# A change to a kernel

A Trainium2 kernel in raw Bass. Each change is traced through the code before it is run; then its result is given, and at the end why.

## The inputs

From the reference program:

~~~python
D_MODEL = 2048
BATCH = 1
SEQ = 512
DEPTH = 1
DEC_BATCH = 1
DEC_SEQ = 32
PAST_LEN = 256
CHUNK = 64
EPS = 1e-6
GDN_HEADS = D_MODEL // 256
GDN_DK = 128
GDN_DV = 128
GDN_QK = GDN_HEADS * GDN_DK
GDN_VW = GDN_HEADS * GDN_DV
CONV_WIDTH = 4
CONV_DIM = 2 * GDN_QK + GDN_VW
ATT_HEADS = D_MODEL // 256
ATT_HD = 128
ATT_W = ATT_HEADS * ATT_HD
BAND_PREV = 8
BAND = (BAND_PREV + 1) * CHUNK
REL_CLIP = 128
N_REL = 2 * REL_CLIP + 1
IN_DIM = CONV_DIM + GDN_VW + 2 * GDN_HEADS + 4 * ATT_W + 2 * D_MODEL
kernel_name = 'hybrid_stream_gdn_bandattn_step'
_drawn_inputs = setup_inputs
def setup_inputs(seed: int = 0) -> dict:
    key = jax.random.key(seed)
    ks = jax.random.split(key, 24)
    f32 = jnp.float32
    n_cached = min(BAND_PREV * CHUNK, PAST_LEN)
    nrm = lambda k, shape, s: jax.random.normal(k, shape, f32) * s
    dt = jnp.exp(jax.random.uniform(ks[12], (DEPTH, GDN_HEADS), f32, np.log(1e-3), np.log(1e-1)))
    return {
        'x_prompt': nrm(ks[0], (BATCH, SEQ, D_MODEL), 1.0),
        'x_sample': nrm(ks[1], (DEC_BATCH, DEC_SEQ, D_MODEL), 1.0),
        'c_prompt': nrm(ks[2], (BATCH, D_MODEL), 1.0),
        'c_sample': nrm(ks[3], (DEC_BATCH, D_MODEL), 1.0),
        'state_conv': nrm(ks[4], (DEPTH, DEC_BATCH, CONV_WIDTH - 1, CONV_DIM), 1.0),
        'state_delta': nrm(ks[5], (DEPTH, DEC_BATCH, GDN_HEADS, GDN_DK, GDN_DV), 0.1),
        'cache_k': nrm(ks[6], (DEPTH, DEC_BATCH, n_cached, ATT_HEADS, ATT_HD), 1.0),
        'cache_v': nrm(ks[7], (DEPTH, DEC_BATCH, n_cached, ATT_HEADS, ATT_HD), 1.0),
        'norm_w': 1.0 + nrm(ks[8], (DEPTH, D_MODEL), 0.02),
        'ada_w': nrm(ks[9], (DEPTH, D_MODEL, 3 * D_MODEL), 0.5 * D_MODEL ** -0.5),
        'ada_b': nrm(ks[10], (DEPTH, 3 * D_MODEL), 0.02),
        'w_in': nrm(ks[11], (DEPTH, D_MODEL, IN_DIM), D_MODEL ** -0.5),
        'conv_w': nrm(ks[13], (DEPTH, CONV_WIDTH, CONV_DIM), 0.5),
        'gdn_a_log': jnp.log(jax.random.uniform(ks[14], (DEPTH, GDN_HEADS), f32, 1.0, 16.0)),
        'gdn_dt_bias': dt + jnp.log(-jnp.expm1(-dt)),
        'gdn_norm_w': 1.0 + nrm(ks[15], (DEPTH, GDN_DV), 0.02),
        'q_norm_w': 1.0 + nrm(ks[16], (DEPTH, ATT_HD), 0.02),
        'k_norm_w': 1.0 + nrm(ks[17], (DEPTH, ATT_HD), 0.02),
        'rel_bias': nrm(ks[18], (DEPTH, ATT_HEADS, N_REL), 0.3),
        'w_proj_a': nrm(ks[19], (DEPTH, GDN_VW, D_MODEL), GDN_VW ** -0.5),
        'w_proj_b': nrm(ks[20], (DEPTH, ATT_W, D_MODEL), ATT_W ** -0.5),
        'w_out': nrm(ks[21], (DEPTH, D_MODEL, D_MODEL), D_MODEL ** -0.5),
    }
def setup_inputs(seed=0):
    import zlib
    import numpy as np
    out = dict(_drawn_inputs(seed))
    spreads = {}
    factors = {'cache_k': 7.454,
     'cache_v': 5.854,
     'gdn_norm_w': 8.0,
     'q_norm_w': 8.0,
     'k_norm_w': 2.886,
     'rel_bias': 8.0}
    for name, (base, spread) in spreads.items():
        noise = np.random.default_rng([zlib.crc32(name.encode()), seed]).standard_normal(out[name].shape)
        drawn = base * np.exp(spread * noise) if base else spread * noise
        out[name] = __import__('jax').numpy.asarray(drawn.astype(out[name].dtype))
    for name, factor in factors.items():
        out[name] = (out[name] * factor).astype(out[name].dtype)
    return out
~~~

## The kernel

This version passes the check below. Parts that the changes do not touch are left out, as marked.

~~~python
from contextlib import ExitStack
import numpy as np
import concourse.bass as bass
from concourse import mybir
F32 = mybir.dt.float32
F32R = mybir.dt.float32r
ACT = mybir.ActivationFunctionType
ALU = mybir.AluOpType
AX = mybir.AxisListType
P = 128
D = 2048
NP = 512
NS = 32
N = NP + NS
HALF = N // 2
KT = D // P
HEADS = 8
NT = NP // P
CH = 64
NCH = NP // CH
EPS = 1e-6
QK = HEADS * P
COL_BA = 4 * QK
COL_B = COL_BA + 2 * HEADS
# ... lines 25 to 30 stand in the diff
PAST = 256
MASKED = -1e30
INV = 184
# ... lines 34 to 38 left out
def constants():
# ... lines 40 to 50 left out
        size = 2 ** level
        out[LEVEL2 + n] = (r // size == c // size) & (r // (size // 2) != c // (size // 2)) & (r > c)
    out[ROWS_A] = (r < CH) & (c >= 0)
# ... lines 54 to 62 stand in the diff
bz bnat_ps bnat bsq x_b y_b bk_y bkw bqn cache_load ct_ps ct bias_load bias btr_ps btr
qk sadd smax pexp pn pt_ps pt pv ob gb_z gb_e sgb k_out v_out cs_ps cs_sb cs_out
o_hi o_lo m_e m_sig mrg_a mrg m_hi m_lo f_g f_ps f_sb x_tail0 x_tail1 y_out0 y_out1
""".split()
class Link:
# ... lines 68 to 73 left out
    def loop(self, i, first, per):
        self.start, self.extra, self.per = self.n, (i - first) * per, per
    def end(self, times):
        assert self.n - self.start == self.per, (self.n - self.start, self.per)
        self.n, self.extra = self.start + self.per * times, 0
def again(h):
    return not (isinstance(h, int) and h == 0)
def is_last(j):
    return isinstance(j, int) and j == KT - 1
def hybrid_layer(nc, io):
    ctx = ExitStack()
    with ctx:
        def sb(name, shape, dt=F32, where=ctx):
            return where.enter_context(nc.sbuf_tensor(name, shape, dt))
# ... lines 88 to 94 stand in the diff
        Hl = sb("Hl", [P, KT, N], F32R)
        Of = sb("Of", [P, KT, N])
        raw = sb("raw", [P, RING, SLOT])
        whi = sb("whi", [P, RING, SLOT], F32R)
        wlo = sb("wlo", [P, RING, SLOT], F32R)
        eye = sb("eye", [P, P])
# ... lines 101 to 106 stand in the diff
        qnw_col = vecT[:, 0, 113:114]
        state_cols = vecT[:, 1, 0:72].rearrange("p (i b) -> p b i", i=3)
        adab_cols = vecT[:, 1, 72:120]
        NG = HEADS * (NT + 1)
        gsz = [P, HEADS, NT + 1]
        beta, gg, Gc, eG, egl = (sb(n, gsz) for n in ("beta", "gg", "Gc", "eG", "egl"))
        glb = sb("glb", [P, 2, HEADS, NT + 1])
        cs = sb("cs", [P, 6, 24])
        masks = ExitStack()
        con = sb("con", [P, NCONST, P], where=masks)
        begin = ExitStack()
# ... lines 118 to 124 stand in the diff
        ce = sb("ce", [P, 2 * KT], where=begin)
        xs = sb("xs", [P, 8], where=begin)
        hA = sb("hA", [P, KT, 2], where=begin)
        wba = sb("wba", [P, KT, 16], where=begin)
        wbs = sb("wbs", [P, 32 * KT + P - 32], F32R, where=begin)
        baT = sb("baT", [32, N], where=begin)
        bar = sb("bar", [P, NT + 1, 32], where=begin)
        bax = sb("bax", [P, 2 * HEADS, NT + 1], where=begin)
        dtb = sb("dtb", [P, 2, HEADS], where=begin)
        gt = [sb(f"gt{i}", gsz, where=begin) for i in range(6)]
        begin.close()
# ... lines 136 to 140 left out
        eT = sb("eT", [P, N + 3], where=heads)
# ... lines 142 to 162 left out
        sm = sb("sm", [P, 2, 4], where=heads)
        heads.close()
        bq, bk = q_nat, k_nat
# ... lines 166 to 172 stand in the diff
        masks.close()
        late = ExitStack()
        Oh = sb("Oh", [P, KT, N], F32R, where=late)
# ... lines 176 to 179 left out
        last = ExitStack()
        fo = sb("fo", [P, 2, N], where=last)
        xr = sb("xr", [P, 2, NT + 1, P], where=last)
        yo = sb("yo", [P, 2, NT + 1, P], where=last)
        last.close()
        w_in = io["w_in"].rearrange("o d n -> (o d) n")
        ada_w = io["ada_w"].rearrange("o d n -> (o d) n")
        wpa = io["w_proj_a"].rearrange("o d n -> (o d) n")
        wpb = io["w_proj_b"].rearrange("o d n -> (o d) n")
        w_out = io["w_out"].rearrange("o d n -> (o d) n")
# ... lines 190 to 200 left out
        def blocks_of(w, row0, col0, count=4):
            return w[row0:row0 + count * P, bass.ds(col0, P)].rearrange("(a p) n -> p a n", p=P)
        def split4(ap):
            return ap.rearrange("p (a n) -> p a n", a=4)
# ... lines 205 to 219 left out
            return cols.unsqueeze(2).to_broadcast([cols.shape[0], cols.shape[1], P])
        block = ctx.enter_context(nc.Block())
        SL_HEAD = 8 * KT
# ... lines 223 to 235 stand in the diff
            for c in range(2):
                for k in range(KT):
                    ada_slot(c, k, D * (1 - c))
            with sp.Fori(0, 3) as i:
                for half in range(2):
# ... lines 241 to 276 stand in the diff
            link(dve.tensor_scalar(t, t, -0.5, 1.5, ALU.mult, ALU.add))
            link(dve.tensor_tensor(y, y, t, ALU.mult))
        def run_head(steps, h, place):
# ... lines 280 to 285 left out
        def run_tail(steps, place):
            for at, step in steps:
                if at == place + GRID:
                    step(HEADS - 1)
        @block.scalar
        def _(act):
            link = Link(act, s["act_link"])
            act.add_instruction(mybir.InstLoadActFuncSet(name=nc.get_next_instruction_name(), act_func_set_id=EXP_LN_SET, engine=mybir.EngineType.Activation))
            def a_evac(i):
                def go(h):
                    pair = i % 2
                    act.wait_ge(s["used"], h * 32 + (SL_HEAD + 4 * (i + 1)))
                    if not again(h):
                        act.wait_ge(s["zeroed"], 1)
# ... lines 300 to 305 left out
                    act.copy(cin[:, 3 + NP:6 + NP], state_cols[:, h + 8 * i, :]).then_inc(s["cin_ready"], 1)
                return go
            def a_exp(i):
                def go(h):
# ... lines 310 to 312 left out
                    act.activation(eT[:, :], cacc[:, :], ACT.Exp, scale=-1.0).then_inc(s["exp_a"], 1)
                return go
            def evac_nat(ps_sem, sb_sem, dst, count, bank_a):
                def go(h):
                    act.wait_ge(s[ps_sem], h * 3 + count)
                    act.copy(dst[:, 0:NT, :], tiles(bank_a))
                    act.copy(dst[0:NS, NT, :], ps[0:NS, bank_a + 1, 0:P]).then_inc(s[sb_sem], 1)
# ... lines 320 to 331 left out
            def a_lnexp(x_sem, y_sem, lo, n):
# ... lines 333 to 337 left out
            def a_trev(dst, n):
                def go(h):
                    act.wait_ge(s["tr_a"], h * 4 + (1, 3, 4)[n])
                    if n < 2:
                        act.copy(dst[:, 0:NP], bank(G1))
                        act.copy(dst[:, NP:N], ps[:, G2, 0:NS]).then_inc(s["tra_act"], 1)
                    else:
                        act.copy(qgw[:, CH:CH + 4 * 256].rearrange("p (t n) -> p t n", n=256)[:, :, 0:P], tiles(G1))
                        act.copy(qgw[:, NCH * P + NS:NCH * P + 2 * NS], ps[:, G2, 0:NS]).then_inc(s["tra_act"], 1)
# ... lines 347 to 367 left out
            def a_o(n):
                def go(h):
# ... lines 370 to 372 left out
                    else:
                        c = n - 1
                        r0 = CH * (c % 2)
# ... lines 376 to 432 left out
            def b_exp(i):
                def go(h):
                    rows = P if i < NT else NS
# ... lines 436 to 440 left out
            def b_pt(i):
                def go(h):
# ... lines 443 to 447 left out
                    if i < NT:
                        n = (i + 1) * P
                        act.copy(PT[:, 0:n], ps[:, A2, 0:n]).then_inc(s["pt"], 1)
                    else:
                        act.copy(PT[:, 0:2 * NS], ps[:, A2, 0:2 * NS])
                        act.copy(PT[0:NS, 2 * NS:3 * NS], ps[0:NS, A2, 2 * NS:3 * NS]).then_inc(s["pt"], 1)
                return go
            def head_loads(h):
                if not again(h):
                    act.dma_start(kwb[:, :], bass.AP(io["k_norm_w"].tensor, io["k_norm_w"].offset, [[0, P], [1, P]])).then_inc(s["row_load"], 16)
# ... lines 458 to 464 left out
                rows = relx[h, :]
                act.dma_start(Bp[:, :], bass.AP(rows.tensor, rows.offset, [[1, P], [1, 2 * P]])).then_inc(s["bias_load"], 16)
# ... lines 467 to 493 left out
            act.dma_start(con[:, :, :], io["con"]).then_inc(s["c_load"], 16)
            act.dma_start(eye[:, :], io["con"][:, IDENT, :]).then_inc(s["c_load"], 16)
            act.dma_start(vrow[0:96, 0, :], io["conv_w"].rearrange("o i (b c) -> (o i b) c", c=P)).then_inc(s["c_load"], 16)
            act.dma_start(vrow[96:112, 0, :], io["norm_w"].rearrange("o (b c) -> (o b) c", c=P)).then_inc(s["c_load"], 16)
            act.dma_start(vrow[112:113, 0, :], io["gdn_norm_w"]).then_inc(s["c_load"], 16)
            act.dma_start(vrow[113:114, 0, :], io["q_norm_w"]).then_inc(s["c_load"], 16)
            act.dma_start(vrow[0:72, 1, :], io["state_conv"].rearrange("o b i (c d) -> (o b i c) d", d=P)).then_inc(s["c_load"], 16)
            act.dma_start(vrow[72:120, 1, :], io["ada_b"].rearrange("o (b c) -> (o b) c", c=P)).then_inc(s["c_load"], 16)
            act.dma_start(crow[0:KT, :], io["c_prompt"].rearrange("b (t d) -> (b t) d", d=P)).then_inc(s["c_load"], 16)
            act.dma_start(crow[KT:2 * KT, :], io["c_sample"].rearrange("b (t d) -> (b t) d", d=P)).then_inc(s["c_load"], 16)
# ... lines 504 to 510 left out
            act.dma_start(wba[:, :, :], w_in[:, COL_BA:COL_BA + 16].rearrange("(k p) n -> p k n", p=P)).then_inc(s["wba_load"], 16)
            for n, name in enumerate(("gdn_dt_bias", "gdn_a_log")):
                row = io[name]
                act.dma_start(dtb[:, n, :], bass.AP(row.tensor, row.offset, [[0, P], [1, HEADS]])).then_inc(s["row_load"], 16)
            for c in range(LEAD):
                split_hi(act, 0, c)
            act.wait_ge(s["cT_ps"], 1)
            act.copy(cv[:, :, :].rearrange("p k g -> p g k"), ps[:, G2, 0:2 * KT].rearrange("p (g k) -> p g k", g=2))
# ... lines 519 to 525 stand in the diff
                rows = rows_of(t)
                if k == 1:
                    act.wait_ge(s[f"x_load{t % 2}"], 16 * (t // 2 + 1))
                    act.activation(junk_rows(rows), split4(xn[t % 2][0:rows, :]), ACT.Square, accum_out=xs[0:rows, 0:1]).then_inc(s["x_ss"], 1)
                if k == 3:
                    act.wait_ge(s["x_e"], 2 * t + 1)
                    link(act.activation(xs[0:rows, 2:3], xs[0:rows, 1:2], ACT.Ln))
                    act.activation(xs[0:rows, 3:4], xs[0:rows, 2:3], ACT.Exp, scale=-0.5).then_inc(s["x_e"], 1)
                if k in (8, 10, 12, 14):
                    q = k // 2 - 4
                    act.wait_ge(s["xt_ps"], 4 * t + q + 1)
                    out = xT[:, 4 * q:4 * q + 4, t * P:t * P + rows]
                    act.copy(out, tiles(G1 + q % 2)[:, :, 0:rows]).then_inc(s["xt"], 1)
                if k == 14 and t + 2 <= NT:
                    x_in(t + 2)
            def h_high(k):
                act.wait_ge(s["h_full"], k + 1)
                act.activation(Hh[:, k, :], xT[:, k, :], ACT.Copy).then_inc(s["h_hi"], 1)
            for c in range(8):
                for k in range(KT):
# ... lines 546 to 550 left out
                    if c == 5 and k == 15:
                        act.wait_ge(s["wba_load"], 16)
                        act.activation(wbs2[:, :, 0, :], wba[:, :, :], ACT.Copy).then_inc(s["wba_hi"], 1)
            for k in range(12, KT):
                h_high(k)
            def beta_rows(h):
                act.wait_ge(s["ba_ps"], 1)
                act.copy(halves(baT[:, :]), ps[0:32, G1:G1 + 2, 0:HALF]).then_inc(s["baT"], 1)
            def beta_nat(h):
                act.wait_ge(s["ba_turn"], 1)
                act.copy(bar[:, 0:NT, :], ps[:, A1, 0:32 * NT].rearrange("p (t n) -> p t n", n=32))
                act.copy(bar[0:NS, NT, :], ps[0:NS, A1, 32 * NT:32 * NT + 32]).then_inc(s["ba_sb"], 1)
            def gate_exps(h):
                act.wait_ge(s["g_e1"], 1)
                link(act.activation(gt[0][:, :, :], bax[:, 0:HEADS, :], ACT.Exp, scale=-1.0))
                act.activation(gt[2][:, :, :], gt[1][:, :, :], ACT.Exp, scale=-1.0)
                act.activation(dtb[:, 1, :], dtb[:, 1, :], ACT.Exp).then_inc(s["g_e2"], 1)
            def gate_ln(h):
                act.wait_ge(s["g_e1"], 2)
                act.activation(gt[4][:, :, :], gt[3][:, :, :], ACT.Ln).then_inc(s["g_e3"], 1)
            def gate_sums(h):
                act.wait_ge(s["cum_ps"], 1)
                act.copy(Gc[:, :, :], ps[:, G2, 0:NG].rearrange("p (h t) -> p h t", h=HEADS))
                act.activation(eG[:, :, :], ps[:, G2, 0:NG].rearrange("p (h t) -> p h t", h=HEADS), ACT.Exp)
                act.copy(gt[0][:, :, :], ps[:, G2, NG:2 * NG].rearrange("p (h t) -> p h t", h=HEADS))
                act.activation(glb[:, :, :, :], ps[:, G2, 2 * NG:4 * NG].rearrange("p (a h t) -> p a h t", a=2, h=HEADS), ACT.Exp).then_inc(s["cum_sb"], 1)
# ... lines 577 to 598 stand in the diff
            act.wait_ge(s["cs_sb"], 1)
            pc = io["p_conv"].rearrange("o b i (c d) -> (o b i c) d", d=P)
            sc = io["s_conv"].rearrange("o b i (c d) -> (o b i c) d", d=P)
# ... lines 602 to 604 left out
            def branches_high(place):
                if place == 3:
                    act.wait_ge(s["oa"], HEADS)
                    act.wait_ge(s["ob"], 5 * HEADS)
                    act.wait_ge(s["s_out"], 32 * HEADS)
                    act.wait_ge(s["k_out"], 32 * HEADS)
                    act.wait_ge(s["v_out"], 32 * HEADS)
                    act.wait_ge(s["cs_out"], 16 * 3)
                    act.wait_ge(s["ada_cps"], 12)
                if 3 <= place < 3 + KT // 2:
                    for k in (2 * (place - 3), 2 * (place - 3) + 1):
                        act.activation(Oh[:, k, :], Of[:, k, :], ACT.Copy).then_inc(s["o_hi"], 1)
            def merged_high(k):
                act.wait_ge(s["used"], SL_OUT - 4)
                act.wait_ge(s["mrg"], k + 1)
                act.activation(Hh[:, k, :], Of[:, k, :], ACT.Copy).then_inc(s["m_hi"], 1)
            def merge(j):
                for place in range(24):
# ... lines 623 to 629 left out
                    for v in range(2):
                        if place == 8 * v + 8:
                            act.wait_ge(s["used"], j * 12 + SL_MERGE + 4 * (v + 1))
# ... lines 633 to 641 left out
            act.wait_ge(s["used"], SL_OUT)
            def out_load(j, b):
                act.dma_start(xr[:, b, 0:NT, :], x_p[:, bass.ds(j * P, P)].rearrange("(t p) d -> p t d", p=P)).then_inc(x_tail[b], 16)
                act.dma_start(xr[0:NS, b, NT, :], x_s[:, bass.ds(j * P, P)]).then_inc(x_tail[b], 16)
# ... lines 646 to 656 left out
            def store(j, b):
                act.wait_ge(s["f_sb"], j + 1)
                act.dma_start(y_p[:, bass.ds(j * P, P)].rearrange("(t p) d -> p t d", p=P), yo[:, b, 0:NT, :]).then_inc(y_out[b], 16)
                act.dma_start(y_s[:, bass.ds(j * P, P)], yo[0:NS, b, NT, :]).then_inc(y_out[b], 16)
# ... lines 661 to 683 left out
        def _(dve):
# ... lines 685 to 697 left out
            def inverse_in_parts(places, ready, use):
                def part(n):
# ... lines 700 to 791 left out
            def v_new(n):
                def go(h):
                    r0, rows, t = chunk(n)
# ... lines 795 to 801 left out
            def state(n):
                def go(h):
                    r0, rows, t = chunk(n)
# ... lines 805 to 821 left out
            def gate(e_sem, z, sem):
                def go(h):
                    dve.tensor_tensor(z[:, :], z[:, :], eT[:, 0:N], ALU.mult).then_inc(s[sem], 1)
# ... lines 825 to 843 left out
            def soft(i):
                def go(h):
                    rows, n = rows_of(i), keys_of(i)
# ... lines 847 to 860 left out
                    dve.tensor_tensor(p[:, n - width:n], ps[0:rows, A1, n - width:n], near, ALU.add).then_inc(s["sadd"], 1)
                    dve.wait_ge(s["sadd"], h * 5 + i + 1)
                    dve.tensor_reduce(sm[0:rows, i % 2, 0:1], p, AX.X, ALU.max, negate=True).then_inc(s["smax"], 1)
                return go
            def prob(i):
                def go(h):
                    rows = rows_of(i)
                    dve.wait_ge(s["pexp"], h * 5 + i + 1)
                    link(dve.reciprocal(sm[0:rows, i % 2, 2:3], sm[0:rows, i % 2, 1:2]))
                    dve.tensor_scalar(scores(i), scores(i), sm[0:rows, i % 2, 2:3], None, ALU.mult).then_inc(s["pn"], 1)
                return go
            def out_b(i):
                def go(h):
                    rows = rows_of(i)
# ... lines 875 to 878 left out
                    dve.tensor_tensor(Of[:, h + HEADS, cols], ps[:, A2, 0:rows], sgb[:, cols], ALU.mult).then_inc(s["ob"], 1)
# ... lines 880 to 890 left out
            steps += [(58 + 2 * max(n - 1, 0), v_new(n)) for n in range(9)] + [(59 + 2 * max(n - 1, 0), state(n)) for n in range(9)]
            steps += [(63 + 4 * i, soft(i)) for i in range(5)] + [(66 + 4 * i, prob(i)) for i in range(5)]
            steps += [(71 + 4 * i, out_b(i)) for i in range(5)]
# ... lines 894 to 900 stand in the diff
            link(dve.tensor_scalar(ce[:, :], ce[:, :], 1.0, None, ALU.add))
            link(dve.reciprocal(ce[:, :], ce[:, :]))
            dve.tensor_tensor(cvs[:, :, :], cv[:, :, :], ce[:, :].rearrange("p (g k) -> p k g", g=2), ALU.mult).then_inc(s["cT"], 1)
            dve.wait_ge(s["cw_hi"], 1)
            dve.tensor_tensor(cw4[:, :, 2:4], cvs[:, :, :], cw4[:, :, 0:2].bitcast(F32), ALU.subtract).then_inc(s["cw"], 1)
            def x_norm(t, k):
                rows = rows_of(t)
                if k == 2:
                    dve.wait_ge(s["x_ss"], t + 1)
                    dve.tensor_scalar(xs[0:rows, 1:2], xs[0:rows, 0:1], 1.0 / D, EPS, ALU.mult, ALU.add).then_inc(s["x_e"], 1)
                if k == 4:
                    dve.wait_ge(s["x_e"], 2 * t + 2)
                    rsqrt_newton(link, dve, xs[0:rows, 3:4], xs[0:rows, 1:2], xs[0:rows, 4:5])
# ... lines 914 to 920 stand in the diff
                                  adab_cols[:, blk:blk + 4].unsqueeze(2).to_broadcast([P, 4, 2]), ALU.add).then_inc(s["ada_col"], 1)
            def h_scale(q):
                ks = slice(4 * q, 4 * q + 4)
                dve.wait_ge(s["xt"], 4 * (NT + 1))
                dve.wait_ge(s["ada_col"], 2 * q + 2)
                link(dve.tensor_scalar(hA[:, ks, :], modT[:, KT + 4 * q:KT + 4 * q + 4, :], 1.0, None, ALU.add))
                link(dve.tensor_tensor(hA[:, ks, :], hA[:, ks, :], norm_col[:, ks].unsqueeze(2).to_broadcast([P, 4, 2]), ALU.mult))
            def h_block(k):
# ... lines 929 to 931 left out
                dve.tensor_scalar(xT[:, k, NP:N], xT[:, k, NP:N], hA[:, k, 1:2], modT[:, k, 1:2], ALU.mult, ALU.add).then_inc(s["h_full"], 1)
            def mod_cols(c):
                mod_col(c, 4 * (c // 2) + (KT if c % 2 == 0 else 0))
            for c in range(8):
                for k in range(KT):
# ... lines 937 to 945 left out
                    if c == 6 and k == 0:
                        dve.wait_ge(s["wba_hi"], 1)
                        dve.tensor_tensor(wbs2[:, :, 1, :], wba[:, :, :], wbs2[:, :, 0, :].bitcast(F32), ALU.subtract).then_inc(s["wba_lo"], 1)
# ... lines 949 to 953 left out
            def gate_in(h):
                dve.wait_ge(s["ba_sb"], 1)
                link(dve.tensor_tensor(bax[:, :, :], bar[:, :, 0:16].rearrange("p t n -> p n t"), bar[:, :, 16:32].rearrange("p t n -> p n t"), ALU.add))
                dve.wait_ge(s["row_load"], 32)
                link(dve.tensor_tensor(a_in, a_in, dtb[:, 0, :].unsqueeze(2).to_broadcast(gsz), ALU.add))
                link(dve.tensor_scalar(gt[1][:, :, :], a_in, -1.0, None, ALU.mult))
                dve.tensor_tensor(gt[1][:, :, :], gt[1][:, :, :], a_in, ALU.max).then_inc(s["g_e1"], 1)
            def gate_beta(h):
                dve.wait_ge(s["g_e2"], 1)
                link(dve.tensor_scalar(gt[0][:, :, :], gt[0][:, :, :], 1.0, None, ALU.add))
                dve.reciprocal(beta[:, :, :], gt[0][:, :, :])
                dve.tensor_scalar(gt[3][:, :, :], gt[2][:, :, :], 1.0, None, ALU.add).then_inc(s["g_e1"], 1)
            def gate_decay(h):
                dve.wait_ge(s["g_e1"], 2)
                stt(gt[5][:, :, :], gt[3][:, :, :], -1.0, gt[2][:, :, :], ALU.add, ALU.subtract)
                link(dve.reciprocal(gt[0][:, :, :], gt[3][:, :, :]))
                link(dve.tensor_tensor(gt[5][:, :, :], gt[5][:, :, :], gt[0][:, :, :], ALU.mult))
                dve.wait_ge(s["g_e3"], 1)
                link(dve.tensor_tensor(gt[4][:, :, :], gt[4][:, :, :], gt[5][:, :, :], ALU.subtract))
# ... lines 973 to 975 left out
                dve.memset(gg[2 * NS:P, :, NT], 0.0).then_inc(s["g_g"], 1)
            def gate_rest(h):
                dve.wait_ge(s["cum_sb"], 1)
# ... lines 979 to 1012 stand in the diff
                            dve.tensor_tensor(Ol[:, k, :], Of[:, k, :], Oh[:, k, :].bitcast(F32), ALU.subtract).then_inc(s["o_lo"], 1)
                    if is_last(j) and place >= 18:
                        for k in range(2 * (place - 18), 2 * (place - 18) + 2):
# ... lines 1016 to 1021 left out
                    if place == 20:
                        dve.wait_ge(s["used"], j * 12 + SL_MERGE + 10)
                        dve.wait_ge(s["m_sig"], j * 2 + 2)
                        dve.tensor_tensor(halves(tmp[:, :]), acc(0), halves(sg[0][:, :]), ALU.mult).then_inc(s["mrg_a"], 1)
                dve.wait_ge(s["used"], j * 12 + SL_MERGE + 12)
                link(dve.tensor_tensor(halves(sg[1][:, :]), acc(1), halves(sg[1][:, :]), ALU.mult))
                dve.tensor_tensor(Of[:, j, :], tmp[:, :], sg[1][:, :], ALU.add).then_inc(s["mrg"], 1)
            merge(0)
            with dve.Fori(1, KT - 1) as j:
                link.loop(j, 1, 3)
                merge(j)
            link.end(KT - 2)
            merge(KT - 1)
            for k in range(12, KT):
                merged_low(k)
            def out_unit(i, b, more):
# ... lines 1038 to 1044 stand in the diff
                        residual(i - 1, 1)
                dve.wait_ge(s["used"], j * 4 + SL_OUT + 4)
                if again(i):
# ... lines 1048 to 1052 left out
            def residual(i, b, first=False):
                dve.wait_ge(s["f_ps"], i * 2 + b + 1)
                dve.wait_ge(x_tail[b], i * 32 + 32)
                if again(i) and not first:
# ... lines 1057 to 1068 left out
        def _(pool):
# ... lines 1070 to 1076 left out
            def square_a(i):
                def go(h):
                    src = (q_nat, k_nat)[i]
# ... lines 1080 to 1084 left out
                    pool.tensor_tensor(sqb[:, :, :], src[:, :, :], src[:, :, :], mul).then_inc(s["sq_a"], 1)
# ... lines 1086 to 1090 left out
            def scaled(h):
# ... lines 1092 to 1094 left out
                for dst, src, c in ((qn, q_nat, SC_Q), (qg, q_nat, SC_QG), (kbg, k_nat, SC_KBG), (kg, k_nat, SC_KG)):
                    pool.tensor_tensor(dst[:, :, :], src[:, :, :], wide(st[:, c, :]), mul).then_inc(s["pool_a"], 1)
# ... lines 1097 to 1099 left out
            def zero_state(h):
                if again(h):
                    pool.wait_ge(s["s_out"], h * 32)
                pool.tensor_tensor(St[:, :], eye[:, :], eye[:, :], ALU.subtract).then_inc(s["s_zero"], 1)
# ... lines 1104 to 1123 left out
            def square_b(i):
                def go(h):
                    src = (bq, bk)[i]
# ... lines 1127 to 1143 left out
                pool.tensor_tensor(Hl[:, k, :], xT[:, k, :], Hh[:, k, :].bitcast(F32), ALU.subtract).then_inc(s["h_lo"], 1)
# ... lines 1145 to 1153 left out
            def body(h):
                for place in range(GRID):
                    if not again(h):
                        run_head([(16, gates_there)], h, place)
                    run_head(steps, h, place)
# ... lines 1159 to 1164 left out
        def _(pe):
            mm = pe.matmul
# ... lines 1167 to 1271 left out
            def chunk_new(n):
                def go(h):
# ... lines 1274 to 1277 left out
                    r0 = CH * ((n - 1) % 2)
                    o0, rows, t = CH - r0, CH, (n - 1) // 2
# ... lines 1280 to 1365 left out
            def products(base, c, half, Xh, Xl, k0, pair, start, stop):
                r = c % RING
                if half == 0:
                    pe.wait_ge(s["lo"], base + (c + 1))
                for n in range(2):
                    w = slice((2 * half + n) * P, (2 * half + n + 1) * P)
                    k = k0 + n
                    passes = [(whi, Xh), (whi, Xl), (wlo, Xh)]
                    for m, (weights, X) in enumerate(passes):
                        for a in range(2):
                            ins = mm(ps[:, 2 * pair + a, 0:HALF], weights[:, r, w], X[:, k, a * HALF:(a + 1) * HALF],
                                     start=start and n == 0 and m == 0, stop=stop and n == 1 and m == 2)
                if half == 1:
                    ins.then_inc(s["used"], 1)
            pe.wait_ge(s["c_load"], 16 * 10)
            turn(ps[:, A1, 0:114], vrow[0:114, 0, :], 114)
            turn(ps[:, A1, P:P + 120], vrow[0:120, 1, :], 120).then_inc(s["vec_ps"], 1)
            turn(ps[:, G2, 0:2 * KT], crow[:, :], 2 * KT).then_inc(s["cT_ps"], 1)
            def ada_slot(n, c, k):
                if n == 0:
                    pe.wait_ge(s["cw"], 1)
                if k == 0 and c >= 2:
                    pe.wait_ge(s["ada_row"], c - 1)
                pe.wait_ge(s["lo"], n + 1)
# ... lines 1390 to 1403 stand in the diff
                pe.wait_ge(s["x_n"], t + 1)
                if 4 * t + q >= 2:
                    pe.wait_ge(s["xt"], 4 * t + q - 1)
                for b in range(4):
                    k = 4 * q + b
                    ins = turn(ps[:, G1 + q % 2, b * P:b * P + rows], xn[t % 2][0:rows, k * P:(k + 1) * P], rows)
                ins.then_inc(s["xt_ps"], 1)
            for c in range(8):
                for k in range(KT):
                    ada_slot(KT * c + k, c, k)
# ... lines 1414 to 1418 left out
            def beta_rows(h):
                pe.wait_ge(s["wba_lo"], 1)
                pe.wait_ge(s["xt"], 4 * (NT + 1))
# ... lines 1422 to 1426 left out
                ins.then_inc(s["ba_ps"], 1)
            def beta_turn(h):
                pe.wait_ge(s["baT"], 1)
                for t in range(NT + 1):
                    rows = rows_of(t)
                    ins = turn(ps[0:rows, A1, 32 * t:32 * t + 32], baT[:, t * P:t * P + rows], 32)
                ins.then_inc(s["ba_turn"], 1)
            def cumulate(h):
                pe.wait_ge(s["g_g"], 1)
# ... lines 1436 to 1438 left out
                ins.then_inc(s["cum_ps"], 1)
            def pair_free(u, h):
                if u == 0 and again(h):
                    pe.wait_ge(s["bz"], h * 3)
                if u == 0 and not again(h):
                    pe.wait_ge(s["ada_row"], 8)
                if u == 1:
                    if again(h):
                        pe.wait_ge(s["gb_z"], h)
                    else:
                        pe.wait_ge(s["ada_col"], 8)
# ... lines 1450 to 1455 left out
            def body(h):
                for place in range(GRID):
                    u, part = divmod(place, 8)
                    if part == 0 and u > 0:
                        pair_free(u, h)
                    if place == 0:
                        pair_free(0, h)
                    if not again(h) and u == 0:
                        pe.wait_ge(s["h_lo"], 2 * part + 2)
                    products(h * 32 + SL_HEAD, place // 2, place % 2, Hh, Hl, 2 * part, u % 2, part == 0, part == 7)
                    if not again(h):
                        run_head([(8, beta_rows), (9, beta_turn), (13, cumulate)], h, place)
                    run_head(steps, h, place)
            body(0)
            with pe.Fori(1, HEADS) as h:
                body(h)
            for g in range(4 * KT):
# ... lines 1473 to 1479 stand in the diff
                if g % 2 == 0:
                    run_tail(steps, g // 2)
            mod_turn(11)
            pe.wait_ge(s["tails"], 3 * HEADS)
            csr = cs[:, :, :].rearrange("p i b -> p (i b)")
            pe.wait_ge(s["sadd"], 5 * HEADS)
            turn(ps[:, A1, 0:P], csr[:, 0:P])
            turn(ps[0:16, A1, P:2 * P], csr[:, P:P + 16]).then_inc(s["cs_ps"], 1)
            def merge(j):
                for u, (c0, count, Xh, Xl, k0) in enumerate(((0, 4, Hh, Hl, 0), (4, 4, Hh, Hl, 0), (8, 2, Oh, Ol, 0), (10, 2, Oh, Ol, 8))):
                    if u < 2:
                        if again(j):
                            pe.wait_ge(s["mrg_a" if u == 0 else "mrg"], j)
                        else:
                            pe.wait_ge(s["ada_row"] if u == 0 else s["ada_col"], 12)
                    else:
                        pe.wait_ge(s["m_e"], j * 2 + u - 1)
# ... lines 1497 to 1503 stand in the diff
            def out_turn(j, b):
                pe.wait_ge(s["f_g"], j + 1)
                if again(j):
                    pe.wait_ge(s["f_sb"], j)
                to_nat(fo[:, b, :], G1).then_inc(s["f_ps"], 1)
            def out_unit(i, b):
                j = i * 2 + b
                if again(i):
                    pe.wait_ge(s["f_g"], j - 1)
                else:
                    pe.wait_ge(s["mrg_a" if b == 0 else "mrg"], KT)
# ... lines 1515 to 1521 stand in the diff
            out_unit(0, 1)
            with pe.Fori(1, KT // 2) as i:
                out_unit(i, 0)
# ... lines 1525 to 1528 left out
_INS = ["x_prompt", "x_sample", "c_prompt", "c_sample", "state_conv", "state_delta", "cache_k", "cache_v", "norm_w", "ada_w",
        "ada_b", "w_in", "conv_w", "gdn_a_log", "gdn_dt_bias", "gdn_norm_w", "q_norm_w", "k_norm_w", "rel_bias", "w_proj_a",
        "w_proj_b", "w_out"]
_OUTS = {"y_prompt": (1, NP, D), "y_sample": (1, NS, D), "p_conv": (1, 1, 3, 3 * QK), "p_delta": (1, 1, HEADS, P, P),
         "p_k": (1, 1, NP, HEADS, P), "p_v": (1, 1, NP, HEADS, P), "s_conv": (1, 1, 3, 3 * QK),
         "s_delta": (1, 1, HEADS, P, P), "s_k": (1, 1, NS, HEADS, P), "s_v": (1, 1, NS, HEADS, P)}
def kernel(**inputs):
# ... lines 1536 to 1542 left out
    io = {n: nc.dram_tensor(f"in_{n}", a.shape, mybir.dt.from_np(a.dtype), kind="ExternalInput").ap() for n, a in arrays.items()}
    for n, shape in _OUTS.items():
        io[n] = nc.dram_tensor(f"out_{n}", shape, F32, kind="ExternalOutput").ap()
# ... lines 1546 to 1548 left out
~~~

## The check

Each version is built for the chip and then run in the instruction-level simulator with its race detector on. The run must end, and the outputs must be finite and agree with the reference within bounds. A version can fail by a data race, a semaphore race, a deadlock, NaN or inf, wrong values, a read of memory that it has not written, or a refusal by the build. The simulator fills memory that was never written with NaN and refuses most reads of bytes that still belong to an earlier tile.

## Change 1, to the kernel above

~~~diff
--- before.py
+++ after.py
@@ -25,6 +25,7 @@
 COL_M = COL_B + 4 * QK
 IN_DIM = COL_M + 2 * D
 RING = 4
+RING_START = 8
 SLOT = 512
 LEAD = 2
 GRID = 64
@@ -54,9 +55,9 @@
     out[ROWS_B] = (r >= CH) & (c >= 0)
     return np.ascontiguousarray(out.transpose(1, 0, 2))
 SEMAPHORES = """
-c_load x_load0 x_load1 wba_load row_load vec_ps vec_sb cT_ps cT_e cT cw_hi cw x_ss x_e x_n xt_ps xt ada_row ada_cps ada_col
-h_full h_hi h_lo wba_hi wba_lo cleared ba_ps baT ba_turn ba_sb g_e1 g_e2 g_e3 g_g cum_ps cum_sb cum_d gates zeroed
-hi lo used act_link dve_link pool_link
+c_load x_load0 x_load1 wba_load row_load vec_ps cT_ps cT_e cT cw_hi cw x_ss x_e x_n xt_ps xt ada_row ada_cps ada_col
+h_full h_hi h_lo wba_hi wba_lo ba_ps baT ba_turn ba_sb g_e1 g_e2 g_e3 g_g cum_ps cum_sb cum_d gates zeroed
+hi lo used act_link dve_link
 cin_ready conv_done exp_a act_ready bss tails nat_ps nat_a sq_a ss_a x_a y_a scal_a knb_a pool_a gbc tr_a tra_act tra_dve
 grow_ps diff et em mt_ps mt at_ps at m_ps m bm st0 lx_ps lx ly_ps ly lt_ps lt w_ps w_sb u_ps u_sb
 sa_ps vn sb_ps so ss_new s_load s_zero s_out sq_o x_o y_o on_o o_ps oa ga_z ga_e sga
@@ -88,7 +89,7 @@
         s = {n: ctx.enter_context(nc.semaphore(n)) for n in SEMAPHORES}
         x_tail = [s["x_tail0"], s["x_tail1"]]
         y_out = [s["y_out0"], s["y_out1"]]
-        landed = [ctx.enter_context(nc.semaphore(f"landed{r}")) for r in range(RING)]
+        landed = [ctx.enter_context(nc.semaphore(f"landed{r}")) for r in range(RING_START)]
         ps = ctx.enter_context(nc.psum_tensor("ps", [P, 8, 512], F32))
         G1, G2, A1, A2 = 4, 5, 6, 7
         Hh = sb("Hh", [P, KT, N], F32R)
@@ -101,6 +102,7 @@
         modT = sb("modT", [P, 3 * KT, 2])
         vecT = sb("vecT", [P, 2, P])
         cw = sb("cw", [P, 4 * KT + P - 4], F32R)
+        cvs = sb("cvs", [P, KT, 2])
         conv_cols = vecT[:, 0, 0:96].rearrange("p (i b) -> p b i", i=4)
         norm_col = vecT[:, 0, 96:112]
         gnw_col = vecT[:, 0, 112:113]
@@ -118,7 +120,6 @@
         xT = sb("xT", [P, KT, N], where=begin)
         xn = [sb(f"xn{i}", [P, D], where=begin) for i in range(2)]
         cv = sb("cv", [P, KT, 2], where=begin)
-        cvs = sb("cvs", [P, KT, 2], where=begin)
         mrow = sb("mrow", [4, SLOT], where=begin)
         vrow = sb("vrow", [P, 2, P], where=begin)
         crow = sb("crow", [2 * KT, P], where=begin)
@@ -166,7 +167,8 @@
         kT, qT, PT = knT, qnT, kbT
         Pb = [Xs, B0]
         csT = cacc[:, 0:2 * P].rearrange("p (a n) -> p a n", a=2)
-        mrows = [mrow, eT[0:4, 0:SLOT]]
+        mrows = [mrow, eT[0:2, 0:SLOT]]
+        raw_start = Of[:, :, :].rearrange("p k n -> p (k n)")[:, 0:RING_START * SLOT].rearrange("p (r n) -> p r n", n=SLOT)
         cw4 = cw[:, 0:4 * KT].rearrange("p (k c) -> p k c", c=4)
         wbs2 = wbs[:, 0:32 * KT].rearrange("p (k a n) -> p k a n", a=2, n=16)
         (SS_Q, SS_K, X_Q, X_K, Y_Q, Y_K, T_Q, T_K, SC_Q, SC_QG, SC_KB, SC_KBG, SC_KG) = range(13)
@@ -223,13 +225,16 @@
         SL_GATE = SL_HEAD + 32 * HEADS
         SL_MERGE = SL_GATE + 4 * KT
         SL_OUT = SL_MERGE + 12 * KT
+        LANDED_START = 16 * SL_HEAD // RING_START
+        SPLIT_MERGE = SL_MERGE - 4 * KT
+        SPLIT_OUT = SL_OUT - 4 * KT
         @block.sync
         def _(sp):
             def ada_slot(c, k, col):
-                r = k % RING
-                if not (isinstance(c, int) and c == 0 and k < RING):
-                    sp.wait_ge(s["lo"], c * KT + (k - RING + 1))
-                sp.dma_start(raw[:, r, :], ada_w[k * P:(k + 1) * P, bass.ds(col, SLOT)]).then_inc(landed[r], 16)
+                r = k % RING_START
+                if not (isinstance(c, int) and c == 0 and k < RING_START):
+                    sp.wait_ge(s["lo"], c * KT + (k - RING_START + 1))
+                sp.dma_start(raw_start[:, r, :], ada_w[k * P:(k + 1) * P, bass.ds(col, SLOT)]).then_inc(landed[r], 16)
             def slot(n, r, src):
                 sp.wait_ge(s["lo"], n - RING + 1)
                 sp.dma_start(split4(raw[:, r, :]), src).then_inc(landed[r], 16)
@@ -241,36 +246,59 @@
                     for k in range(KT):
                         ada_slot(i * 2 + 2 + half, k, i * SLOT + (SLOT + D * (1 - half)))
             unit_cols = [0, QK, 2 * QK, 3 * QK, COL_B, COL_B + QK, COL_B + 2 * QK, COL_B + 3 * QK]
-            with sp.Fori(0, HEADS) as h:
+            def head_slots(h, first):
                 for u, col in enumerate(unit_cols):
                     for k4 in range(4):
                         c = 4 * u + k4
-                        slot(h * 32 + (SL_HEAD + c), c % RING, blocks_of(w_in, 512 * k4, h * P + col))
+                        src = blocks_of(w_in, 512 * k4, h * P + col)
+                        if first and c < RING:
+                            sp.wait_ge(s["lo"], SL_HEAD - RING_START + c + 1)
+                            sp.dma_start(split4(raw[:, c, :]), src).then_inc(landed[c], 16)
+                        else:
+                            slot(h * 32 + (SL_HEAD + c), c % RING, src)
+            head_slots(0, True)
+            with sp.Fori(1, HEADS) as h:
+                head_slots(h, False)
             for c in range(4):
                 for k in range(KT):
-                    ada_slot(SL_GATE // KT + c, k, 2 * D + c * SLOT)
-            def merge_slots(i):
+                    n = SL_GATE + KT * c + k
+                    sp.wait_ge(s["lo" if n < SL_GATE + RING else "used"], n - RING + 1)
+                    sp.dma_start(raw[:, k % RING, :], ada_w[k * P:(k + 1) * P, 2 * D + c * SLOT:2 * D + (c + 1) * SLOT]).then_inc(landed[k % RING], 16)
+            def merge_slots(i, first):
                 for c in range(12):
                     if c < 8:
                         src = blocks_of(w_in, 512 * (c % 4), i * P + (COL_M - P + D * (c // 4)))
                     else:
                         src = blocks_of(wpa if c < 10 else wpb, 512 * (c % 2), i * P - P)
-                    slot(i * 12 + (SL_MERGE - 12 + c), c % RING, src)
-            with sp.Fori(1, KT + 1) as i:
-                merge_slots(i)
+                    if first and c < RING:
+                        sp.wait_ge(s["used"], SL_MERGE + c - RING + 1)
+                        sp.dma_start(split4(raw[:, c, :]), src).then_inc(landed[c], 16)
+                    else:
+                        slot(i * 12 + (SPLIT_MERGE - 12 + c), c % RING, src)
+            merge_slots(1, True)
+            with sp.Fori(2, KT + 1) as i:
+                merge_slots(i, False)
             with sp.Fori(0, KT) as j:
                 for c in range(4):
-                    slot(j * 4 + SL_OUT + c, c, blocks_of(w_out, 512 * c, j * P))
+                    slot(j * 4 + SPLIT_OUT + c, c, blocks_of(w_out, 512 * c, j * P))
         def split_hi(act, base, c):
             r = c % RING
-            act.wait_ge(landed[r], base * (16 // RING) + ((c - r) * (16 // RING) + 16))
+            if isinstance(base, int) and base + c < SL_HEAD:
+                r0 = (base + c) % RING_START
+                act.wait_ge(landed[r0], 16 * ((base + c) // RING_START + 1))
+                src = raw_start[:, r0, :]
+            else:
+                act.wait_ge(landed[r], base * (16 // RING) + ((c - r - SL_HEAD) * (16 // RING) + 16 + LANDED_START))
+                src = raw[:, r, :]
             if not (isinstance(base, int) and base + c < RING):
                 act.wait_ge(s["used"], base + (c - RING + 1))
-            act.activation(whi[:, r, :], raw[:, r, :], ACT.Copy).then_inc(s["hi"], 1)
+            act.activation(whi[:, r, :], src, ACT.Copy).then_inc(s["hi"], 1)
         def split_lo(dve, base, c):
             r = c % RING
+            start = isinstance(base, int) and base + c < SL_HEAD
+            src = raw_start[:, (base + c) % RING_START, :] if start else raw[:, r, :]
             dve.wait_ge(s["hi"], base + (c + 1))
-            dve.tensor_tensor(wlo[:, r, :], raw[:, r, :], whi[:, r, :].bitcast(F32), ALU.subtract).then_inc(s["lo"], 1)
+            dve.tensor_tensor(wlo[:, r, :], src, whi[:, r, :].bitcast(F32), ALU.subtract).then_inc(s["lo"], 1)
         def rsqrt_newton(link, dve, y, x, t):
             link(dve.tensor_tensor(t, y, y, ALU.mult))
             link(dve.tensor_tensor(t, t, x, ALU.mult))
@@ -519,7 +547,7 @@
             act.activation(ce[:, :], ps[:, G2, 0:2 * KT], ACT.Exp, scale=-1.0).then_inc(s["cT_e"], 1)
             act.wait_ge(s["vec_ps"], 1)
             act.copy(vecT[:, 0, 0:114], ps[:, A1, 0:114])
-            act.copy(vecT[:, 1, 0:120], ps[:, A1, P:P + 120]).then_inc(s["vec_sb"], 1)
+            act.copy(vecT[:, 1, 0:120], ps[:, A1, P:P + 120])
             act.wait_ge(s["cT"], 1)
             act.activation(cw4[:, :, 0:2], cvs[:, :, :], ACT.Copy).then_inc(s["cw_hi"], 1)
             def x_work(t, k):
@@ -577,22 +605,23 @@
             def gate_last(h):
                 act.wait_ge(s["cum_d"], 1)
                 act.activation(egl[:, :, :], gt[1][:, :, :], ACT.Exp).then_inc(s["gates"], 1)
-            def body(h):
+            def body(h, last=False):
                 for place in range(GRID):
-                    if place % 2 == 0:
+                    if place % 2 == 0 and not (last and place // 2 + LEAD >= 32):
                         split_hi(act, h * 32 + SL_HEAD, place // 2 + LEAD)
                     if not again(h):
                         run_head([(9, beta_rows), (10, beta_nat), (11, gate_exps), (12, gate_ln), (14, gate_sums), (15, gate_last)], h, place)
                     run_head(steps, h, place)
             body(0)
-            with act.Fori(1, HEADS) as h:
+            with act.Fori(1, HEADS - 1) as h:
                 link.loop(h, 1, ACT_LINKS)
                 body(h)
-            link.end(HEADS - 1)
+            link.end(HEADS - 2)
+            body(HEADS - 1, True)
             for place in range(32):
-                split_hi(act, SL_GATE, 2 * place + LEAD)
-                split_hi(act, SL_GATE, 2 * place + 1 + LEAD)
                 run_tail(steps, place)
+            for c in range(LEAD):
+                split_hi(act, SL_MERGE, c)
             act.wait_ge(s["cs_ps"], 1)
             act.copy(csT[:, 0, :], ps[:, A1, 0:P])
             act.copy(csT[0:16, 1, :], ps[0:16, A1, P:2 * P]).then_inc(s["cs_sb"], 1)
@@ -894,7 +923,7 @@
             steps.sort(key=lambda x: x[0])
             dve.memset(bar[:, :, :], 0.0)
             dve.memset(cw[:, :].bitcast(F32), 0.0)
-            dve.memset(wbs[:, :].bitcast(F32), 0.0).then_inc(s["cleared"], 1)
+            dve.memset(wbs[:, :].bitcast(F32), 0.0)
             for c in range(LEAD):
                 split_lo(dve, 0, c)
             dve.wait_ge(s["cT_e"], 1)
@@ -914,7 +943,7 @@
                     dve.tensor_scalar(xn[t % 2][0:rows, :], xn[t % 2][0:rows, :], xs[0:rows, 3:4], None, ALU.mult).then_inc(s["x_n"], 1)
             def mod_row(c):
                 dve.wait_ge(s["used"], KT * (c + 1) if c < 8 else SL_GATE + KT * (c - 7))
-                dve.tensor_copy(mrows[c // 8][:, :], ps[0:4, c % 2, :]).then_inc(s["ada_row"], 1)
+                dve.tensor_copy(mrows[c // 8][:, :], ps[0:4 if c < 8 else 2, c % 2, :]).then_inc(s["ada_row"], 1)
             def mod_col(c, blk):
                 dve.wait_ge(s["ada_cps"], c + 1)
                 dve.tensor_tensor(modT[:, blk:blk + 4, :], ps[:, 2, 0:8].rearrange("p (b g) -> p b g", g=2),
@@ -979,34 +1008,35 @@
                 dve.tensor_tensor(gt[1][:, :, :], gt[0][:, :, :], Gc[:, :, :], ALU.subtract).then_inc(s["cum_d"], 1)
             def gates_there(h):
                 dve.wait_ge(s["gates"], 1)
-            def body(h):
+            def body(h, last=False):
                 for place in range(GRID):
-                    if place % 2 == 0:
+                    if place % 2 == 0 and not (last and place // 2 + LEAD >= 32):
                         split_lo(dve, h * 32 + SL_HEAD, place // 2 + LEAD)
                     if not again(h):
                         run_head([(10, gate_in), (11, gate_beta), (12, gate_decay), (15, gate_rest), (17, gates_there)], h, place)
                     run_head(steps, h, place)
             body(0)
-            with dve.Fori(1, HEADS) as h:
+            with dve.Fori(1, HEADS - 1) as h:
                 link.loop(h, 1, DVE_LINKS)
                 body(h)
-            link.end(HEADS - 1)
+            link.end(HEADS - 2)
+            body(HEADS - 1, True)
             for place in range(32):
-                split_lo(dve, SL_GATE, 2 * place + LEAD)
-                split_lo(dve, SL_GATE, 2 * place + 1 + LEAD)
                 run_tail(steps, place)
                 if place % 8 == 7:
                     mod_row(8 + place // 8)
                 if place % 8 == 1 and place > 8:
                     mod_col(8 + place // 8 - 1, 2 * KT + 4 * (place // 8 - 1))
             mod_col(11, 2 * KT + 12)
+            for c in range(LEAD):
+                split_lo(dve, SPLIT_MERGE, c)
             def merged_low(k):
                 dve.wait_ge(s["m_hi"], k + 1)
                 dve.tensor_tensor(Hl[:, k, :], Of[:, k, :], Hh[:, k, :].bitcast(F32), ALU.subtract).then_inc(s["m_lo"], 1)
             def merge(j):
                 for place in range(24):
                     if place % 2 == 0:
-                        split_lo(dve, j * 12 + SL_MERGE, place // 2 + LEAD)
+                        split_lo(dve, j * 12 + SPLIT_MERGE, place // 2 + LEAD)
                     if not again(j) and 3 <= place < 3 + KT // 2:
                         for k in (2 * (place - 3), 2 * (place - 3) + 1):
                             dve.wait_ge(s["o_hi"], k + 1)
@@ -1038,7 +1068,7 @@
                 j = i * 2 + b
                 for c in range(4):
                     if more or c + LEAD < 4:
-                        split_lo(dve, i * 8 + SL_OUT, 4 * b + c + LEAD)
+                        split_lo(dve, i * 8 + SPLIT_OUT, 4 * b + c + LEAD)
                     if c == 1 and b:
                         residual(i, 0)
                     if c == 1 and not b and again(i):
@@ -1390,14 +1420,21 @@
                 for m, weights in enumerate((whi, wlo)):
                     ins = mm(ps[:, c % 2, :], cw[:, 4 * k:4 * k + P], weights[:, n % RING, :], start=k == 0 and m == 0, stop=k == KT - 1 and m == 1)
                 ins.then_inc(s["used"], 1)
+            def gate_slot(n, c, k):
+                if k == 0:
+                    pe.wait_ge(s["ada_row"], c - 1)
+                r = n % RING
+                pe.wait_ge(landed[r], 16 * ((n - SL_HEAD) // RING + 1) + LANDED_START)
+                mm(ps[0:2, c % 2, :], cvs[:, k, :], raw[:, r, :], start=k == 0, stop=k == KT - 1).then_inc(s["used"], 1)
             def mod_turn(c):
                 pe.wait_ge(s["ada_row"], c + 1)
                 if c:
                     pe.wait_ge(s["ada_col"], c)
+                rows, parts = (4, 2) if c < 8 else (2, 1)
                 for b in range(4):
-                    for part in range(2):
-                        ins = mm(ps[:, 2, 2 * b:2 * b + 2], mrows[c // 8][:, b * P:(b + 1) * P], eye[0:4, 2 * part:2 * part + 2],
-                                 start=part == 0, stop=part == 1)
+                    for part in range(parts):
+                        ins = mm(ps[:, 2, 2 * b:2 * b + 2], mrows[c // 8][:, b * P:(b + 1) * P], eye[0:rows, 2 * part:2 * part + 2],
+                                 start=part == 0, stop=part == parts - 1)
                 ins.then_inc(s["ada_cps"], 1)
             def x_turn(t, q):
                 rows = rows_of(t)
@@ -1473,7 +1510,7 @@
                 c, k = 8 + g // KT, g % KT
                 if g == 0:
                     pe.wait_ge(s["bz"], 3 * HEADS)
-                ada_slot(SL_GATE + g, c, k)
+                gate_slot(SL_GATE + g, c, k)
                 if k == 3 and c > 8:
                     pe.wait_ge(s["gb_z"], HEADS)
                     mod_turn(c - 1)
@@ -1497,7 +1534,7 @@
                     for n in range(2 * count):
                         if u >= 2 and not again(j):
                             pe.wait_ge(s["o_lo"], k0 + 2 * n + 2)
-                        products(j * 12 + SL_MERGE, c0 + n // 2, n % 2, Xh, Xl, k0 + 2 * n, u % 2, n == 0, n == 2 * count - 1)
+                        products(j * 12 + SPLIT_MERGE, c0 + n // 2, n % 2, Xh, Xl, k0 + 2 * n, u % 2, n == 0, n == 2 * count - 1)
             merge(0)
             with pe.Fori(1, KT) as j:
                 merge(j)
@@ -1515,7 +1552,7 @@
                 for n in range(8):
                     if not again(i) and b == 0:
                         pe.wait_ge(s["m_lo"], 2 * n + 2)
-                    products(i * 8 + SL_OUT, 4 * b + n // 2, n % 2, Hh, Hl, 2 * n, b, n == 0, n == 7)
+                    products(i * 8 + SPLIT_OUT, 4 * b + n // 2, n % 2, Hh, Hl, 2 * n, b, n == 0, n == 7)
                     if n == 1 and (again(i) or b):
                         out_turn(j - 1, 1 - b)
             out_unit(0, 0)
~~~

### Trace

1. The hunks, in order.
   - `RING_START = 8`. Semaphores `vec_sb`, `cleared` and `pool_link` go. `landed` grows from 4 to 8.
   - `cvs` [128,16,2] F32 moves from `begin` to a permanent tensor. `mrows[1]` is now `eT[0:2, 0:SLOT]`. `raw_start` views `Of`, columns 0 to 4095.
   - New constants are `LANDED_START`, `SPLIT_MERGE` and `SPLIT_OUT`. The sync queue has new waits for start, first head, gate and first merge slots.
   - `split_hi`/`split_lo` choose `raw_start` or `raw`. ACT and DVE peel head 7, drop the gate splits and add a merge lead.
   - The increment on the `vecT` copy and the one on the `wbs` memset go.
   - `mod_row` copies two rows for c>=8. PE gains `gate_slot`, and `mod_turn` uses one part for c>=8. Merge and out bases for `lo` change.

2. Numbers. SL_HEAD=128, SL_GATE=128+256=384, SL_MERGE=448, SL_OUT=448+192=640. LANDED_START=16*128/8=256, SPLIT_MERGE=384, SPLIT_OUT=576. `used` counts all slots, while `hi` and `lo` now skip the 64 gate slots.

3. Start ring on the sync queue. Slots 0 to 7 go unwaited. Slot 8 (c=0, k=8) waits `lo` >= 1, so slot 0 was split. In the Fori at i=0, half=0, k=0, c=2: `lo` >= 25, freeing slot 24 for slot 32, both r=0. The last slot, 127, waits `lo` >= 120 for slot 119, r=7. Each `landed[r]` therefore has at most one DMA in flight, since `lo` follows `hi` and `hi` follows `landed`. That heeds the Trainium skill's DMA page on two in-flight DMAs sharing a semaphore. ACT waits 16*(n//8+1): 16 for slot 0, 256 for slot 127. Both match the count.

4. Does the first head slot mix with start traffic on `landed[c]`? Slot 128+c waits `lo` >= 121+c, so slot 120+c (r=c) has landed and been split. ACT waits for slot 128 with base 128, c=0: 512+(0-0-128)*4+16+256=272, which is 256+16. Reached instead as base 0, c=128: (128-128)*4+272=272, the same. Slot 132 takes `slot`, with `lo` >= 129. This closes.

5. `raw_start` lies in `Of[:, 0..7]`: 4096 elements out of 8*544=4352. Who else touches those bytes before slot 127 is split? The printed writers are the head outputs, for example `Of[:, h + HEADS, cols]` (rows 8 and up), and later the merge. DVE enters `body(0)` with base SL_HEAD and lead 2, so its start splits precede it. `junk_rows`, the discarded output of the Square activation during the start, is defined in left-out lines. Where it lives cannot be read, and no verdict is drawn from it.

6. Head 7 peeled. ACT's `body(7, True)` skips places 60 and 62, so its splits stop at c=31, slot 383. DVE does the same. `hi` and `lo` end at 384. The Fori covers heads 1 to 6; `link.end(6)` sets n to start+6*per with extra 0, and `body(7)` adds one more per, which are consecutive targets. `again(7)` is true, as in the loop. Base 352 is an int but not below 128, so `raw` is chosen.

7. Gate DMAs. n=384 to 387 wait `lo` >= n-3, namely 381 to 384, and those counts exist. n=388 waits `used` >= 385: PE has consumed slot 384 straight from `raw`. PE waits for n=384: 16*(256//4+1)+256=1296; ring 0 has 256 from the start, 64 head slots at 16 (1024), and this one, 1296. For n=447: 16*(319//4+1)+256=1536; ring 3 has 256+1024+256=1536. Each reuse of a gate slot follows the increment carried by the reading matmul itself.

8. `gate_slot` operands. The stationary is `cvs[:, k, :]`, K=128, M=2, F32. The moving operand is `raw` [128,512] F32. The output is `ps[0:2, c%2, :]`, one 2 KiB bank, which the PSUM page allows. `cvs` is written by DVE with `cT`; ACT waits `cT` and raises `cw_hi`; DVE waits `cw_hi` and raises `cw`; PE waited `cw` >= 1 at slot 0. Being permanent, `cvs` is no longer overwritten by head tensors. Its growth is 128 bytes per partition.

9. Banks. For c=8 (bank 0) PE has waited `bz` >= 24, so head pair 0 is evacuated. c=10 waits `ada_row` >= 9, so row 8 was copied. c=11 waits 10. `start=k==0` clears quadrant 0 only, and rows 0 and 1 are the only rows read. Merge products start with their own `start` after `ada_row` >= 12, so no stale bits matter.

10. Row arithmetic. Formerly rows 0,1 held the high part of c and rows 2,3 the low part, added by two identity slices. Now two full-fp32 rows go through `eye[0:2, 0:2]`, part 0 only, start and stop both true. The values are the same quantity without the split.

11. Does `eT` stay ordered now that ACT's gate splits no longer tie it to DVE? ACT's printed `eT` write is the exponential, and the gate step on DVE reads `eT[:, 0:N]` to form the gates. The tail at place 7 is grid 71, where `run_tail` runs `out_b(0)`, a reader of `sgb`, before `mod_row(8)`. So the last gate is already formed, and DVE has waited in `out_b(0)` for `sgb`, the increment that the gate step carries. `mod_row(9)` at place 15 follows `mod_col(8)` at place 9, which waits `ada_cps` >= 9, so PE's read of the earlier row is over. The pairs at 17/23 and 25/31 close likewise.

12. Is there a cycle in the tail? DVE at place 7 needs `used` >= 400, which PE reaches at g=15 after `run_tail` up to place 7. PE at g=16 needs only `ada_row` >= 8; at g=19 `mod_turn(8)` needs 9, given at DVE place 7. DVE at place 9 needs `ada_cps` 9; PE gives it at g=19, after tail place 9. Dropping splits only removes edges between the queues.

13. Merge lead. The sync queue waits `used` >= 445+c for merge slots 0 to 3, so gate slots 444+c are consumed. ACT `split_hi(act, 448, 0)` waits landed[0] >= 1792+(0-128)*4+272=1552; the ring 0 count is 1280 (start and heads), 256 (gate), 16, so 1552. Its `used` >= 445 also covers the last reader of `whi[0]`, slot 380. This sits ahead of `cs_ps`, but PE needs nothing from ACT after the tail to reach 446. DVE waits `hi` >= 385 after `mod_col(11)`. PE waits `lo` >= 385. Sync slot c=4 waits 384+4-3=385. At i=2, c=0: 24+384-12-3=393, the ninth merge split (c=8, ring 0), which is right.

14. Out phase: `lo` begins at 384+192=576=SPLIT_OUT, and sync, DVE and PE all use it. `used` waits keep SL_OUT. ACT's merge and out splits are in left-out lines; `split_hi` consumes `used` and `landed` with full slot numbers and only increments `hi`, so an SL base fits.

15. Removed increments. No changed line waits on `vec_sb` or `cleared`. DVE reads `vecT` after `cw_hi`, raised by a later ACT instruction, and the ACT queue is strict FIFO by the PSUM page. The `wbs` memset precedes the DVE increments of `cT` and `cw` that ACT depends on before `wbs2`. Any use of `pool_link` would be in left-out lines.

16. Weighing. No printed line gives a fault. The riskiest new access is PE reading `raw` directly while the sync queue refills it; `sp.wait_ge(s["lo" if n < SL_GATE + RING else "used"], n - RING + 1)` closes it. What remains is the unseen location of the start-phase junk output against `raw_start`. The forecast is that the version passes.

Verdict before the run: it passes the check (chance of passing: 80 in 100).

### Result

The version passed the check.

## Why change 1 passed

A near version failed with a semaphore race:

~~~text
SemaphoreRace: SP (I-379) increments semaphore 248:landed0 from 256 to 272 and is not ordered after Activation (I-1478)'s wait for it >= 256, which can be met by SP (I-320) (incremented it to 256) and also by this update: on hardware the wait may pass after either.
~~~

From that version to this one:

~~~diff
--- before.py
+++ after.py
@@ -253,4 +253,5 @@
                         src = blocks_of(w_in, 512 * k4, h * P + col)
                         if first and c < RING:
+                            sp.wait_ge(s["lo"], SL_HEAD - RING_START + c + 1)
                             sp.dma_start(split4(raw[:, c, :]), src).then_inc(landed[c], 16)
                         else:
~~~

The easiest place to break is the handover from the eight-deep start ring to the four-deep ring. Both signal on `landed[0]` to `landed[3]`. Slot 120 brings `landed0` to 256, and head slot 128 brings it to 272.

Their data buffers differ (`raw_start` and `raw`), so no buffer reuse forces an order. The line that gives one is `sp.wait_ge(s["lo"], SL_HEAD - RING_START + c + 1)`. For c=0 it waits for 121, so slot 120 has been split. DVE raises `lo` after `hi`, and ACT raises `hi` after its own wait on `landed0` for 256. That wait is then over before slot 128's DMA is issued.

The near version lacks exactly this line. Its sync queue's last earlier wait was `lo` >= 120, for slot 127, which covers slot 119 only. The message names the pair: SP (I-379) takes `landed0` from 256 to 272 with no order after Activation (I-1478)'s wait for 256.

The checker's rule behind the message is this: an increment that can also meet a wait must be ordered after it, or after the increments that the wait counted. The Trainium skill's DMA page gives the chip's reason: engines finish independently, so two DMAs in flight on one semaphore can fill the count before the first has landed. ACT could then split slot 120 from incomplete bytes. On a chip this was not run.

The trace in hindsight. The forecast was right. Step 4 decided it: slot 128+c waits `lo` >= 121+c, so slot 120+c has landed and been split, which is the order the near version lacks. Step 16 ranked the refill of `raw` under PE's direct reads as riskiest; the near run points to the handover instead. Step 5 left the place of `junk_rows` open, and the pass settles that for the simulator only. Step 11 inferred the last gate read from `out_b(0)` with the placing of `gate` unprinted, and steps 14 and 15 rested on left-out lines for the merge and out splits and for `pool_link`.

To carry over. When a ring changes depth or buffer but keeps its DMA semaphores, check that the first DMA of the new ring waits until the last old DMA on the same semaphore has landed, or until the consumer has passed its wait for it, even though the buffers differ.
